# A change to a kernel

A Trainium2 kernel in raw Bass. Each change is traced through the code before it is run; then its result is given, and at the end why.

## The inputs

From the reference program:

~~~python
D_MODEL = 2048
BATCH = 1
SEQ = 256
DEPTH = 2
GRID_W = 64
CTX_LEN = 256
ROPE_THETA = 10000.0
Q_BLOCK = 128
LN_EPS = 1e-6
RMS_EPS = 1e-6
A_HEADS = 8
A_Q_LORA = 768
A_KV_LORA = 512
A_NOPE = 128
A_ROPE = 64
A_V = 128
A_SCALE = (A_NOPE + A_ROPE) ** -0.5
B_HEADS = 8
B_KV_HEADS = 2
B_GROUP = B_HEADS // B_KV_HEADS
B_HEAD_DIM = 128
B_SCALE = B_HEAD_DIM ** -0.5
A_WIDTH = A_HEADS * A_V
B_WIDTH = B_HEADS * B_HEAD_DIM
ATTN_WIDTH = A_WIDTH + B_WIDTH
ATTN_IN = A_Q_LORA + A_KV_LORA + A_ROPE + B_WIDTH + 2 * B_KV_HEADS * B_HEAD_DIM + ATTN_WIDTH
C_EXPAND = 2
C_WIDTH = C_EXPAND * D_MODEL
C_GROUPS = 16
C_GROUP_DIM = C_WIDTH // C_GROUPS
N_EVEN = (DEPTH + 1) // 2
N_ODD = DEPTH // 2
DEEPNORM_ALPHA = (2.0 * DEPTH) ** 0.25
DEEPNORM_BETA = (8.0 * DEPTH) ** -0.25
DEPTH_2 = 1
CHUNK = 64
D_MIX = D_MODEL
D_CONV = D_MIX // 2
D_SSM = D_MIX - D_CONV
CONV_WIDTH = 31
SSM_GROUP = 16
SSM_GROUPS = D_SSM // SSM_GROUP
SSM_STATE = 64
N_MEM = 256
MEM_HEADS = 4
EPS = 1e-6
def setup_inputs(seed=0):
    out = dict(first_inputs(seed))
    for name, value in second_inputs(seed + 1).items():
        if name != "x":
            out[name + "_2"] = value
    return out
def setup_inputs(seed=0):
    import zlib
    import numpy as np
    out = dict(_drawn_inputs(seed))
    spreads = {}
    factors = {'ctx': 7.685,
     'c_ctx': 4.068,
     'ada_b': 8.0,
     'ln_b': 3.04,
     'wq_b': 7.668,
     'q_lora_norm': 8.0,
     'kv_lora_norm': 8.0,
     'wkv_b': 3.464,
     'q_norm_b': 8.0,
     'k_norm_b': 8.0,
     'conv_ln_b_2': 4.048,
     'ssm_lam_re_2': 64.0,
     'norm_mem_g_2': 8.0,
     'mem_norm_g_2': 6.256,
     'norm_ffn_g_2': 8.0,
     'peer_w_q_2': 2.935,
     'peer_keys_2': 2.911,
     'peer_u_2': 3.246,
     'peer_v_2': 2.948}
    for name, (base, spread) in spreads.items():
        noise = np.random.default_rng([zlib.crc32(name.encode()), seed]).standard_normal(out[name].shape)
        drawn = base * np.exp(spread * noise) if base else spread * noise
        out[name] = __import__('jax').numpy.asarray(drawn.astype(out[name].dtype))
    for name, factor in factors.items():
        out[name] = (out[name] * factor).astype(out[name].dtype)
    return out
~~~

## The kernel

This version passes the check below. Parts that the changes do not touch are left out, as marked.

~~~python
from contextlib import ExitStack
import numpy as np
import concourse.bass as bass
from concourse import mybir
F32 = mybir.dt.float32
F32R = mybir.dt.float32r
U32 = mybir.dt.uint32
ACT = mybir.ActivationFunctionType
ALU = mybir.AluOpType
AX_X = mybir.AxisListType.X
P = 128
D = 2048
KD = D // P
SEQ = 256
NT = SEQ // P
EPS = 1e-6
ALPHA = (2.0 * 2) ** 0.25
Q_LORA, KV_LORA, ROPE_A, HEADS, HD = 768, 512, 64, 8, 128
KV_HEADS = 2
A_SCALE = (HD + ROPE_A) ** -0.5
B_SCALE = HD ** -0.5
# ... lines 22 to 26 left out
PAD = TAPS - 1
# ... lines 28 to 34 left out
HH = 2
# ... lines 36 to 52 left out
class Signal:
    def __init__(self, c, name, by=1):
        self.c, self.sem, self.by, self.value = c, c.ctx.enter_context(c.nc.semaphore(name)), by, 0
    def after(self, *names):
        self.value += self.by
        for name in names:
            assert name not in self.c.moments, name
            self.c.moments[name] = (self.sem, self.value)
        return self.sem
# ... lines 62 to 64 left out
        self.side, self.rate, self.owed = [], 1, 0.0
    def wait_ge(self, *moments):
        for m in moments:
            if m is None:
                continue
            if isinstance(m, Signal):
                sem, value = m.sem, m.value
            else:
                while m not in self.c.moments:
                    self.c.stuck[self.name] = m
                    yield None
                sem, value = self.c.moments[m]
            if self.passed.get(sem.name, 0) < value:
                self.eng.wait_ge(sem, value)
                self.passed[sem.name] = value
    def aside(self, n=None):
        if n is None:
            self.owed += self.rate
            n = int(self.owed)
            self.owed -= n
            if not n:
                return
        left = n or -1
        while self.side and left:
            for step in self.side[0]:
                if step:
                    left -= 1
                    break
                yield None
            else:
                self.side.pop(0)
# ... lines 96 to 99 left out
    def __init__(self, name, W, n0, n1, kc=8, starts=None, every=None, width=512, tiles=NT, rate=None, per=1, by_load=None):
        self.name, self.W, self.n0, self.n1, self.kc = name, W, n0, n1, kc
        self.tiles, self.rate, self.by_load = tiles, rate, by_load
        self.K = W.shape[0] // P
        self.blocks = [(n, min(width, n1 - n)) for n in starts or range(n0, n1, width)]
        self.chunks = list(range(0, self.K, kc))
# ... lines 106 to 114 left out
class Core:
    def __init__(self, nc, ctx, I, out):
        self.nc, self.ctx, self.I, self.out = nc, ctx, I, out
        self.moments, self.stuck = {}, {}
# ... lines 119 to 126 left out
        self.arena = self.sb("arena", [P, ARENA])
# ... lines 128 to 132 left out
        self.unit_kept, self.units, self.unit_next, self.unit_of = None, 2 * RING, 0, {}
# ... lines 134 to 136 left out
        self.lin = Banks([self.ps(f"lin{i}") for i in range(4)])
        self.aux_all = self.ctx.enter_context(nc.psum_tensor("aux", [P, 4 * 512], F32))
        self.aux = Banks([self.aux_all[:, i * 512:(i + 1) * 512] for i in range(4)])
        self.bank = {}
        self.ring_in = [Signal(self, f"ring_in{i}", 16) for i in range(2 * RING)]
        self.pe_full = Signal(self, "pe_bank_full")
        self.pe_used = Signal(self, "pe_weights_used")
        self.v_out = Signal(self, "dve_evicted")
# ... lines 145 to 147 left out
        self.a_out = Signal(self, "act_evicted")
# ... lines 149 to 151 left out
        self.ident = self.sb("ident", [P, P])
# ... lines 153 to 180 left out
        self.conv_rows = nc.dram_tensor("conv_rows", (D_CONV, SEQ + STEPS * STACK), F32, kind="Internal").ap()
        self.phases = nc.dram_tensor("phases", (S_TILES // S_BATCH, P, 2 * S_BATCH * SEQ), F32, kind="Internal").ap()
    def sb(self, name, shape, dt=F32):
# ... lines 184 to 205 left out
    def slot(self, load, *shape):
        n = 1
        for s in shape:
            n *= s
        ap = self.flat[:, self.unit_of[load] * UNIT:self.unit_of[load] * UNIT + n]
        return ap.rearrange("p (a b) -> p a b", a=shape[0]) if len(shape) == 2 else ap
    def col(self, name, j=None):
        a, w = COLS[name]
        return self.colpack[:, a:a + w] if j is None else self.colpack[:, a + j:a + j + 1]
# ... lines 215 to 227 left out
def sp_slot(c, load, units=2, at=None):
# ... lines 229 to 239 left out
    c.unit_of[load] = i
# ... lines 241 to 250 left out
        for ch in L.chunks:
# ... lines 252 to 259 left out
def pe_bank(c, banks, key):
    i = banks.next
    banks.next = (i + 1) % len(banks.banks)
    if banks.holder[i] is not None:
        yield from c.pe.wait_ge(("free", banks.holder[i]))
    banks.holder[i] = key
    c.bank[key] = banks.banks[i]
    return banks.banks[i]
# ... lines 268 to 273 left out
        for ch in L.chunks:
# ... lines 275 to 282 left out
                names += [("used", load)] if t == tiles[-1] else []
# ... lines 284 to 286 left out
def pe_cols(c, L, rhs, ready=lambda ch: ()):
# ... lines 288 to 292 left out
        for ch in L.chunks:
# ... lines 294 to 326 left out
def v_copy_out(c, key, dst, src):
    yield from c.v.wait_ge(("full", key))
    c.nc.vector.tensor_copy(dst, src()).then_inc(c.v_out.after(("free", key)), 1)
def a_copy_out(c, key, dst, src):
    yield from c.a.wait_ge(("full", key))
    c.nc.scalar.copy(dst, src()).then_inc(c.a_out.after(("free", key)), 1)
def rows_free(L, tiles, n0=None):
    return [("free", (L.name, n, t)) for n, _ in L.blocks for t in tiles]
# ... lines 335 to 341 left out
    load = (L.name, n, k - k % L.kc)
# ... lines 343 to 353 left out
    load = (L.name, n, k - k % L.kc)
# ... lines 355 to 370 left out
def pe_split_rows(c, L, x_names, lhs, x_turn=None, at={}, sums=1):
# ... lines 372 to 396 left out
                names += [("used", ("parts", L.name))] if t == L.tiles - 1 and i == L.last else []
# ... lines 398 to 403 left out
def pe_split_cols(c, L, x_name, rhs, x_turn=None, before=None, at={}):
# ... lines 405 to 440 left out
def pe_wide_cols(c, L, x_name, both, x_turn=None, at={}, hi_at=0):
# ... lines 442 to 473 left out
def a_first_halves(c, L, dst, ready=lambda b: (), func=None):
    def out(b):
        n, w = L.blocks[b]
        cols = [(j, dst((n - L.n0) // P + j)) for j in range(w // P)]
# ... lines 478 to 491 left out
            c.nc.vector.tensor_tensor(x, x, c.bank[key][:, SEQ:2 * SEQ], ALU.add).then_inc(c.v_out.after(("free", key)), 1)
    return out
class Job:
    def __init__(self, L, out, x_part=None, side=(), end=None, at={}):
        self.L, self.out, self.x_part, self.side, self.end, self.at = L, out, x_part, side, end, at
# ... lines 497 to 499 left out
    blocks = [(job, i) for job in jobs for i in range(job.L.last + 1)]
# ... lines 501 to 506 left out
        L = job.L
# ... lines 508 to 533 left out
    for load in c.parts_after:
# ... lines 535 to 541 left out
    for key, ks in turn_banks(name, nk, nt):
        yield from c.pe.wait_ge(*(ready(ks[0]) if callable(ready) else ready))
        bank = yield from pe_bank(c, c.aux, key)
# ... lines 545 to 551 left out
def turned(c, key, a, nt, f=P):
    return c.bank[key][0:f, a * nt * P:(a + 1) * nt * P]
def v_turn_out(c, name, dst, nk, nt, gain=None, shift=None, f=P):
    for b, (key, ks) in enumerate(turn_banks(name, nk, nt)):
# ... lines 556 to 567 left out
def a_turn_out(c, name, dst, nk, nt, gain=None, shift=None, f=P):
    for b, (key, ks) in enumerate(turn_banks(name, nk, nt)):
# ... lines 570 to 572 left out
        for a, k in enumerate(ks):
# ... lines 574 to 578 left out
            else:
                ins = c.nc.scalar.activation(dst(k), src, ACT.Identity, bias=shift(k), scale=gain(k))
        ins.then_inc(c.a_out.after(("free", key)), 1)
def turn_free(name, nk, nt):
    return [("free", key) for key, _ in turn_banks(name, nk, nt)]
def v_rstd(c, name, dst, src, mul, tmp, free=()):
# ... lines 585 to 603 left out
def v_row_moments(c, name):
    yield from c.v.wait_ge(c.v_step)
    for t in range(NT):
        ins = c.nc.vector.bn_aggr(c.mv[:, t, :], c.bn[:, t, :, :].rearrange("p a b -> p (a b)"))
# ... lines 608 to 610 left out
def v_layer_norm(c, name, src, dst):
    for t in range(NT):
        for j in range(4):
            ins = c.nc.vector.bn_stats(c.bn[:, t, j, :], src(t)[:, j * 512:(j + 1) * 512])
# ... lines 615 to 622 left out
def a_layer_norm(c, name, src, dst):
    yield from a_rstd(c, name, st_tmp(c, NT))
    yield from c.a.wait_ge(("bias", name))
    for n in range(0, D, 512):
        s = slice(n, n + 512)
        c.nc.scalar.activation(dst(1)[:, s], src(1)[:, s], ACT.Identity, bias=c.st[:, 40:41],
                               scale=c.st[:, 1:2]).then_inc(c.a_step.after(("normed", name, 1, n)), 1)
# ... lines 630 to 651 left out
def a_rms_rows(c, name, src, dst):
    yield from c.a.wait_ge(("rstd", name))
    for n in range(0, D, 512):
        s = slice(n, n + 512)
        c.nc.scalar.activation(dst(1)[:, s], src(1)[:, s], ACT.Identity,
                               scale=c.st[:, 1:2]).then_inc(c.a_step.after(("normed", name, 1, n)), 1)
def v_spread(c, name, col, dst, ready):
    for b in range(4):
        yield from c.v.wait_ge(*(ready if b == 0 else [("full", ("spread", name, b - 1))]))
        for j in range(4):
            ins = c.nc.vector.tensor_scalar(c.diag[:, j, :], c.ident[:, :], col[:, b * 4 + j:b * 4 + j + 1], None, ALU.mult)
        ins.then_inc(c.v_step.after(("diag", name, b)), 1)
        yield True
        key = ("spread", name, b)
        yield from c.v.wait_ge(("full", key))
        c.nc.vector.tensor_copy(dst[:, b * 512:(b + 1) * 512], c.bank[key][:, :]).then_inc(c.v_out.after(("free", key)), 1)
# ... lines 668 to 671 left out
        key = ("spread", name, b)
        bank = yield from pe_bank(c, c.aux, key)
# ... lines 674 to 714 left out
def v_modulated(c, layer, n):
    key, j = ("mod", layer, n), n // P
    yield from c.v.wait_ge(("full", key))
    m = c.mod[:, layer, j:j + 4, 0]
    scale = D <= n < 2 * D
# ... lines 720 to 728 left out
        key = ("mod", layer, n)
        bank = yield from pe_bank(c, c.aux, key)
# ... lines 731 to 747 left out
    act(t1, th, ACT.Sin, scale=0.5).then_inc(step.after(("ph", "sin")), 1)
def v_phases(c):
# ... lines 750 to 773 left out
    for out, x0, x1, op in ((t1, t1, t1, ALU.mult), (cs, t1, None, None), (t0, c.rho[:, :], cs, ALU.mult),
# ... lines 775 to 779 left out
        if out is cs:
            ins = vs(cs, x0, -2.0, 1.0, ALU.mult, ALU.add)
        elif op is None:
            ins = c.nc.vector.reciprocal(out, x0)
        elif isinstance(x1, float):
            ins = vs(out, x0, x1, None, op)
        else:
            ins = vt(out, x0, x1, op)
# ... lines 788 to 838 left out
MOD_WIDTH = 1024
# ... lines 840 to 845 left out
        self.L = Lin("mem_v_gap%d" % i, c.I["w_kv_mem_2"][0], n, n + GAP_WIDTH, kc=4, width=GAP_WIDTH)
# ... lines 847 to 861 left out
        key = (G.L.name, n, t)
# ... lines 863 to 871 left out
class MemoryInputs:
    def __init__(self, c):
        self.rows = c.ring[:, 0, :].rearrange("p (t d) -> p t d", t=NT)
        self.keys = c.at(16 * K1, KEY_STAGES * 2, SEQ)
        self.T, self.T_flat = c.at(24 * K1, KD, SEQ), c.at(24 * K1, KD * SEQ)
        parts = c.at_r(20 * K1, 2 * KD * SEQ)
        self.mem_both = parts.rearrange("p (a x) -> p a x", a=2)
        self.parts = [parts[:, 0:KD * SEQ], parts[:, KD * SEQ:]]
# ... lines 880 to 890 left out
def beside_memory():
    mods = [[("mod", b, i) for i in range(MOD_LOADS)] for b in range(MOD_BLOCKS)]
    beside = [[("norm", 0, i) for i in range(6)],
# ... lines 894 to 917 left out
    nc, pe, X = c.nc, c.pe, c.mem_in
# ... lines 919 to 947 left out
def v_mod_weights(c):
    nc, X = c.nc, c.mem_in
# ... lines 950 to 953 left out
    for w in range(2):
        ins = nc.vector.tensor_copy(X.cv[:, :, w], c.cv[:, w, :])
    ins.then_inc(c.v_mod.after("cv"), 1)
def v_beside(c):
    nc, v, X = c.nc, c.v, c.mem_in
    copied, added = mod_due(1), mod_due(3)
    for n, s in enumerate(beside_memory()):
# ... lines 961 to 973 left out
        if s[0] == "part" and s[1:4:2] == (0, 0):
# ... lines 975 to 977 left out
            for k in (4 * q + j for j in ks):
                x = c.attn.xT[0][:, k * SEQ:(k + 1) * SEQ]
                ins = nc.vector.tensor_scalar(x, x, c.mod[:, 0, 16 + k, 0:1], c.mod[:, 0, k, 0:1], ALU.mult, ALU.add)
            ins.then_inc(c.v_out.after(("shifted", q, 1)), 1)
        if s[0] == "part" and s[1:4:2] == (1, 0):
# ... lines 983 to 985 left out
            for j, k in enumerate(ks):
                k += 4 * q
                ins = nc.vector.tensor_scalar(c.attn.xT[w][:, k * SEQ:(k + 1) * SEQ], turned(c, key, j, NT),
# ... lines 989 to 993 left out
def v_modulated_both(c, b):
    key, j, n = ("mod0_cols", b), b * MOD_WIDTH // P, MOD_WIDTH // P
    yield from c.v.wait_ge(("full", key))
    m, scale = c.mod[:, 0, j:j + n, :], b * MOD_WIDTH >= D
# ... lines 998 to 1004 left out
    name, X = INPUTS[w], c.mem_in
# ... lines 1006 to 1014 left out
    name, X = INPUTS[w], c.mem_in
# ... lines 1016 to 1024 left out
def a_beside(c):
    nc, a, X = c.nc, c.a, c.mem_in
    for s in beside_memory():
# ... lines 1028 to 1039 left out
        if s[0] == "part":
            _, w, q, i = s
            name, xT = INPUTS[w], c.attn.xT[w]
            if w == 0 and i == 0:
                key, ks = turn_banks((name, q), 4, NT)[0]
                yield from a.wait_ge(("free", key), *[("modulated", b) for b in range(2 * D // MOD_WIDTH)])
                for k in (4 * q + j for j in ks):
                    x = xT[:, k * SEQ:(k + 1) * SEQ]
                    ins = nc.scalar.activation(x, x, ACT.Identity, bias=c.mod[:, 0, k, w:w + 1], scale=c.mod[:, 0, 16 + k, w:w + 1])
# ... lines 1049 to 1052 left out
            elif w and i == 0:
                key, ks = turn_banks((name, q), 4, NT)[i]
                yield from a.wait_ge(("full", key), *[("modulated", b) for b in range(2 * D // MOD_WIDTH)])
                for j, k in enumerate(ks):
                    k += 4 * q
                    ins = nc.scalar.activation(xT[:, k * SEQ:(k + 1) * SEQ], turned(c, key, j, NT), ACT.Identity,
# ... lines 1059 to 1069 left out
    sp.side = [sp_beside(c)]
# ... lines 1071 to 1080 left out
    pe, X = c.pe, c.mem_in
# ... lines 1082 to 1086 left out
    pe.side, pe.owed = [pe_beside(c)], 0.0
# ... lines 1088 to 1092 left out
    v, X = c.v, c.mem_in
# ... lines 1094 to 1101 left out
    v.side, v.owed = [v_beside(c)], 0.0
# ... lines 1103 to 1108 left out
def a_mem(c):
    a, nc, X = c.a, c.nc, c.mem_in
# ... lines 1111 to 1120 left out
    for q in range(4):
        key, ks = banks[2 * q + 1]
        yield from a.wait_ge(("full", key))
        for i, k in enumerate(ks):
            ins = nc.scalar.activation(X.T[:, k, :], turned(c, key, i, NT), ACT.Identity, scale=c.col("memn_g", k))
# ... lines 1126 to 1131 left out
    a.side, a.owed = [a_beside(c)], 0.0
# ... lines 1133 to 1159 left out
    yield from a_jobs(c, [Job(LK, keys_step, x_part, end=lambda: store_keys(len(LK.blocks) - 1)), Job(LV, out)])
# ... lines 1161 to 1179 left out
        self.parts = [[x_parts[:, 0:KD * SEQ], x_parts[:, KD * SEQ:]], [c.at_r((8 + 4 * a) * K1, KD * SEQ) for a in range(2)]]
# ... lines 1181 to 1199 left out
        self.qT = c.at(13 * K1, HEADS, SEQ)
# ... lines 1201 to 1228 left out
SLOT_STEPS, HEAD_STEPS = 5, 3
# ... lines 1230 to 1232 left out
    sp, X = c.sp, c.attn
    sp.owed = 0.0
    for L in X.lins:
# ... lines 1236 to 1249 left out
    nc, pe, X = c.nc, c.pe, c.attn
# ... lines 1251 to 1295 left out
        key = ("ka", 2 * g + h)
        bank = yield from pe_bank(c, c.lin, key)
# ... lines 1298 to 1303 left out
        key = ("va", g, t)
        bank = yield from pe_bank(c, c.lin, key)
# ... lines 1306 to 1314 left out
        key = ("scores", h, t)
        bank = yield from pe_bank(c, c.lin, key)
# ... lines 1317 to 1326 left out
        key = ("probT", h, t)
        bank = yield from pe_bank(c, c.aux, key)
# ... lines 1329 to 1334 left out
    key = ("mix", h)
    bank = yield from pe_bank(c, c.aux, key)
# ... lines 1337 to 1342 left out
        mm = c.nc.tensor.matmul(bank[:, 0:SEQ], v, X.probT(n)[:, k, :], start=(k == 0), stop=(k == 3))
# ... lines 1344 to 1349 left out
    S = sin.unsqueeze(1).broadcast_to([P, heads, half])
# ... lines 1351 to 1365 left out
    nc, v, X, step = c.nc, c.v, c.attn, c.v_step
# ... lines 1367 to 1386 left out
    nc, v, X, step = c.nc, c.v, c.attn, c.v_step
# ... lines 1388 to 1520 left out
def v_scores(c, X, n):
    h = head(n)
    scale = A_SCALE if h < HEADS else B_SCALE
# ... lines 1524 to 1565 left out
def a_attention(c):
    nc, a, X, step = c.nc, c.a, c.attn, c.a_step
    loaded = Signal(c, "qk_norm_in", 16)
# ... lines 1569 to 1626 left out
def a_exp(c, X, n):
    h = head(n)
    scale = A_SCALE if h < HEADS else B_SCALE
# ... lines 1630 to 1783 left out
def a_part_turn(c, name, x, hi, gain=None, shift=None):
    def part(q):
# ... lines 1786 to 1788 left out
        yield from c.a.wait_ge(*turn_free((name, q), 4, NT))
        a_high_of_x(c, name, q, x, hi)
    return part
def pe_transform(c, X):
    yield from c.pe.wait_ge(("dft", "in"))
    for b in range(KD // 2):
# ... lines 1795 to 1801 left out
        mm.then_inc(c.pe_full.after(("full", key)), 1)
        yield True
    yield from idle(TRANSFORM_STEPS - KD // 2)
def v_transform(c, X):
# ... lines 1806 to 1808 left out
    for b in range(KD // 2):
        q, key = b // 2, ("f_F", b)
        F = X.F[:, q % 2, :]
        yield from v.wait_ge(("full", key))
        for a in range(2):
            o = (b % 2 * 2 + a) * SEQ
            ins = nc.vector.tensor_scalar(F[:, o:o + SEQ], c.bank[key][:, a * SEQ:(a + 1) * SEQ],
                                          c.mod[:, 1, 16 + 2 * b + a, 0:1], None, ALU.mult)
        ins.then_inc(c.v_out.after(("free", key)), 1)
# ... lines 1818 to 1841 left out
def pe_channels(c, X, b):
    nc = c.nc
    for g in (2 * b, 2 * b + 1):
# ... lines 1845 to 1856 left out
        mm.then_inc(c.pe_full.after(("full", key)), 1)
# ... lines 1858 to 1861 left out
def v_channels(c, X, g):
# ... lines 1863 to 1869 left out
    nc.vector.tensor_tensor(y[:, :, 0:SIDE + 2:SIDE + 1], y[:, :, 0:SIDE + 2:SIDE + 1], even[:, :, 0:SIDE + 2:SIDE + 1],
                            ALU.mult).then_inc(c.v_out.after(("free", key)), 1)
# ... lines 1872 to 1910 left out
def a_cols_act(c, L, dst, func):
    def out(b):
        n, w = L.blocks[b]
        for j in range(0, w // P, 2):
            key = (L.name, n, j)
            yield from c.a.wait_ge(("full", key))
            c.nc.scalar.activation(dst((n - L.n0) // P + j), pairs(c.bank[key][:, :]), func).then_inc(
                c.a_out.after(("free", key)), 1)
    return out
def v_fourier(c):
# ... lines 1921 to 1926 left out
    def spread():
        yield from v.wait_ge(("used", ("parts", X.u_lin.name)))
# ... lines 1929 to 1940 left out
def a_fourier(c):
    nc, a, X = c.nc, c.a, c.fourier
    loaded = Signal(c, "dft_in", 16)
    nc.scalar.dma_start(X.dft, c.I["dft"].rearrange("(t p) n -> p t n", p=P)).then_inc(loaded.after(("dft", "in")), 16)
# ... lines 1945 to 1965 left out
class Mixer:
# ... lines 1967 to 2012 left out
    def cols(self, a, k):
        if a == 0:
            return self.hi[:, k * SEQ:(k + 1) * SEQ]
        return self.lo[k // 8][:, k % 8 * SEQ:(k % 8 + 1) * SEQ]
# ... lines 2017 to 2043 left out
def sp_stack(c, X, j0):
    place, first, n = ROW_GROUPS[j0]
    loaded = Signal(c, f"conv_rows{j0}", 16)
# ... lines 2047 to 2054 left out
def sp_mixer(c):
# ... lines 2056 to 2072 left out
    yield from c.sp.wait_ge(("used", last_load(L)))
# ... lines 2074 to 2083 left out
def pe_sums_in_turn(c, key, x, ready):
    bank = yield from pe_bank(c, c.aux, key)
    for j in range(NC):
        yield from c.pe.wait_ge(*ready(j))
        mm = c.nc.tensor.matmul(bank[:, 0:SEQ], c.mean[:, :], x[:, j, :], start=(j == 0), stop=(j == NC - 1))
        if j == NC - 1:
            mm.then_inc(c.pe_full.after(("full", key)), 1)
        yield True
def pe_state_inputs(c, X, k, j0):
# ... lines 2093 to 2103 left out
    mm.then_inc(c.pe_full.after(("full", ("bu", k, j0)), *names), 1)
def pe_states_out(c, X, k):
# ... lines 2106 to 2114 left out
    mm.then_inc(c.pe_full.after(("full", key), *names), 1)
# ... lines 2116 to 2134 left out
def pe_conv(c, X, j):
# ... lines 2136 to 2139 left out
    for g in range(STEPS):
        chunk = 2 * j + g // 4
        yield from pe.wait_ge(("tap", chunk))
        for i in range(4):
            mm = c.nc.tensor.matmul(bank[32 * i:32 * i + 32, 0:SEQ], X.taps[chunk][:, i, g % 4, :],
                                    rows[:, i, STACK * g:STACK * g + SEQ], start=(g == 0), stop=(g == STEPS - 1),
                                    skip_group_check=True)
        if g == STEPS - 1:
            mm.then_inc(c.pe_full.after(("full", ("conv", j)), ("used", ("conv_rows", j))), 1)
        if g % 4 == 3:
            yield from pe.aside(1)
def g_taps(c, X, chunk):
    cols = tap_columns(c, chunk)
    for i in range(4):
        ins = c.nc.gpsimd.tensor_tensor(X.taps[chunk][:, i, :, :], c.ident32[:, :].unsqueeze(1).broadcast_to([P, 4, 32]),
                                        cols[:, i, :].unsqueeze(2).broadcast_to([P, 4, 32]), ALU.mult)
    ins.then_inc(c.g_step.after(("tap", chunk)), 1)
    yield None
def a_taps(c, X, chunk):
    late = chunk + LATE_CHUNKS - len(X.taps)
    yield from c.a.wait_ge(("free", ("ys", 2 * late + 1)) if late >= 0 else ("used", ("parts", X.u_lin.name)))
    cols = tap_columns(c, chunk)
    for i in range(4):
        for g in range(4):
            ins = c.nc.scalar.activation(X.taps[chunk][:, i, g, :], c.ident32[:, :], ACT.Copy, scale=cols[:, i, g:g + 1])
    ins.then_inc(c.a_step.after(("tap", chunk)), 1)
# ... lines 2166 to 2204 left out
def pe_row_sums(c, name, x):
# ... lines 2206 to 2212 left out
    mm.then_inc(c.pe_full.after(("full", key)), 1)
# ... lines 2214 to 2299 left out
def v_mixer(c):
# ... lines 2301 to 2315 left out
    def conv_out(b):
# ... lines 2317 to 2320 left out
        else:
            for i in range(2):
                j = 2 * (b - 1) + 2 * i
                yield from v.wait_ge(("free", (L.name, n, 2 * i)), ("free", (L.name, L.blocks[b - 1][0], 2 * i)))
                cols = X.cpad[:, j:j + 2, PAD:PAD + SEQ]
                vt(cols, cols, pairs(X.sg[:, i, :]), ALU.mult).then_inc(step.after(("cpad", j // 2)), 1)
# ... lines 2327 to 2380 left out
def a_mixer(c):
    nc, a, X, step = c.nc, c.a, c.mixer, c.a_step
    U, L = X.u_lin, X.c_lin
    loaded = Signal(c, "s5_c_in", 16)
    a.side, a.owed = [], 0.0
    yield from a.wait_ge(("H", "post", 1))
    nc.scalar.activation(c.mean[:, :], c.ones[:, :], ACT.Copy, scale=1.0 / D_CONV).then_inc(step.after("mean"), 1)
    nc.scalar.dma_start(X.C.rearrange("p a b h -> p (a b h)"), c.I["s5_c"]).then_inc(loaded.after(("s5_c", "in")), 16)
# ... lines 2389 to 2396 left out
    def cols_out(b):
# ... lines 2398 to 2402 left out
        else:
            for i in range(2):
                key = (L.name, n, 2 * i)
                yield from a.wait_ge(("full", key), ("cpad", i) if b == 3 else None)
                nc.scalar.activation(X.sg[:, i, :], c.bank[key][:, :], ACT.Sigmoid).then_inc(c.a_out.after(("free", key)), 1)
    yield from a_jobs(c, [Job(U, states_out, x_part, at={1: lambda b: nothing() if b else a_gap_values_out(c, c.fourier.G)})])
    def conv_out(j):
        key = ("conv", j)
        yield from a.wait_ge(("full", key))
        nc.scalar.activation(X.convT[:, j, :], c.bank[key][:, 0:SEQ], ACT.Identity, bias=c.col("conv_b", j)).then_inc(
# ... lines 2413 to 2433 left out
    def conv_silu(half):
        for k in range(4 * half, 4 * half + 4):
            yield from a.wait_ge(("conv_normed", k // 2))
            nc.scalar.activation(X.convT[:, k, :], X.cen[:, k, :], ACT.Silu, bias=c.col("conv_ln_b", k),
                                 scale=c.col("conv_ln_g", k)).then_inc(
                step.after(*([("conv_silu", half)] if k % 4 == 3 else [])), 1)
    def high(q):
        g = GROUP_NORMS[q // 2][1]
        yield from a.wait_ge(("conv_silu", q) if q < 2 else ("gated", q - 2))
        for k in range(4 * q, 4 * q + 4):
            s = slice(k * SEQ, (k + 1) * SEQ)
            nc.scalar.activation(X.y_hi[:, s], X.y[:, s], ACT.Copy, scale=c.col(g, k % NC)).then_inc(
# ... lines 2446 to 2519 left out
def pe_ffn_rows(c):
    H, L = c.memory.H, c.memory.L
    return pe_part_turn(c, "ffn_x", lambda t: H[:, t, :], lambda k: added(L, k // 4))
def v_ffn_rows(c, q):
    X = c.experts
    return v_turn_out(c, ("ffn_x", q), lambda k: X.cols(4 * q + k), 4, NT, gain=lambda k: c.col("ffn_g", 4 * q + k))
def a_ffn_rows(c, q):
    X = c.experts
    return a_turn_out(c, ("ffn_x", q), lambda k: X.cols(4 * q + k), 4, NT, gain=lambda k: c.col("ffn_g", 4 * q + k))
def v_ffn_gained(c, q):
    X, L = c.experts, c.memory.L
    n, w = L.blocks[q]
    yield from c.v.wait_ge(("ffn_g", "in"), *added(L, q))
    for t in range(NT):
        c.nc.vector.tensor_tensor(X.hn[:, t, n:n + w], X.H[:, t, n:n + w], X.g_row[:, n:n + w], ALU.mult).then_inc(
            c.v_step.after(("ffn_gained", q, t)), 1)
# ... lines 2536 to 2541 left out
def a_mem_rows(c):
    X = c.memory
    return a_part_turn(c, "mem_x", X.x, X.hr[0], gain=lambda k: c.col("mem_g", k))
# ... lines 2545 to 2552 left out
def sp_memory(c):
    L = c.memory.L
    yield from sp_weights(c, c.memory.q_lin)
    loaded = Signal(c, "ffn_g_in", 16)
    for i, (n, w, ch) in enumerate((n, w, ch) for n, w in L.blocks for ch in L.chunks):
        yield from sp_load(c, (L.name, n, ch), L.src(n, w, ch), L.kc, w, units=L.units)
        if i == 3:
# ... lines 2560 to 2565 stand in the diff
    yield from g.wait_ge(*MEM_STORED, ("memv", "gap", 0), ("memv", "gap", 1), ("low", "mem_x", 3))
    c.nc.gpsimd.dma_start(X.KT, c.memk).then_inc(keys.after(("keys", "back")), 16)
    c.nc.gpsimd.dma_start(X.VV, c.memv).then_inc(values.after(("values", "back")), 16)
def pe_memory(c):
    nc, pe, X, KH = c.nc, c.pe, c.memory, c.memory.KH
    turn = only(3, 2, pe_mem_rows(c))
    def scores(h):
        yield from pe.wait_ge(("keys", "back"), ("free", (X.q_lin.name, X.q_lin.blocks[2 * h + 1][0], 1)))
        key = ("mem_scores", h)
        bank = yield from pe_bank(c, c.aux, key)
        for t in range(NT):
            for k in range(KH):
                mm = nc.tensor.matmul(bank[:, t * SEQ:(t + 1) * SEQ], X.qT[:, h * KH + k, t * P:(t + 1) * P],
                                      X.KT[:, h * KH + k, :], start=(k == 0), stop=(k == KH - 1))
        mm.then_inc(c.pe_full.after(("full", key)), 1)
    def turn_probs(h):
        key = ("mem_probT", h)
        bank = yield from pe_bank(c, c.aux, key)
# ... lines 2584 to 2588 left out
        mm.then_inc(c.pe_full.after(("full", key)), 1)
    def mix(h):
        yield from pe.wait_ge(("free", ("mem_probT", h)), ("values", "back"))
        for j in range(0, KH, 2):
# ... lines 2593 to 2599 left out
            mm.then_inc(c.pe_full.after(("full", key)), 1)
# ... lines 2601 to 2604 left out
def v_memory(c):
# ... lines 2606 to 2614 left out
    def largest(h):
# ... lines 2616 to 2620 left out
        for t in range(NT):
            yield from v.wait_ge(("mem_max", h, t), ("mem_x", "scale"))
# ... lines 2623 to 2652 left out
def a_memory(c):
# ... lines 2654 to 2656 left out
    def exponentials(h):
        key = ("mem_scores", h)
        for t in range(NT):
            yield from a.wait_ge(("mem_bias", h, t))
            names = [("mem_exp", h, t)] + ([("free", key)] if t == NT - 1 else [])
            nc.scalar.activation(X.prob[:, h % 2, t, :], c.bank[key][:, t * SEQ:(t + 1) * SEQ], ACT.Exp,
                                 bias=tmp(h, t)[:, 1:2], scale=X.scale[:, t:t + 1], accum_out=tmp(h, t)[:, 2:3]).then_inc(
                c.a_out.after(*names), 1)
    def mixed_out(h):
        key = ("mem_out", h, 0)
        yield from a.wait_ge(("full", key))
        nc.scalar.copy(X.oT[:, h * KH:h * KH + 2, :], pairs(c.bank[key][:, :])).then_inc(c.a_out.after(("free", key)), 1)
# ... lines 2669 to 2682 left out
class Experts:
    def __init__(self, c):
# ... lines 2685 to 2716 left out
        self.gate_skip = small[:, 14, 0:HH * TOPK]
# ... lines 2718 to 2724 left out
        self.buf_of = {}
        self.tables = (c.I["peer_u_2"][0], c.I["peer_v_2"][0])
        self.sums, self.added, self.diag_holder = {}, None, {}
    def diag_of(self, t, k):
        return sum(1 for j in range(k) if on_pe(t, j)) % 4
# ... lines 2730 to 2736 stand in the diff
WEIGHTS_BEHIND = 4
NO_ROW = 4 * E_KEYS * E_KEYS
def gather_order():
    scored = [(t, 0, k) for t in range(NT) for k in range(E_SLOTS)]
    added = [(t, 1, k) for t in range(NT) for k in range(E_SLOTS)]
    order = scored[:LAG]
    for n in range(len(added)):
        order.append(added[n])
# ... lines 2745 to 2756 left out
    return (done[0], done[2] // TOPK) if done in last else None
def choice_at(t, k):
    n = t * GROUPS + k // (HH * TOPK) + 1
    i = k % (HH * TOPK)
    if n == NT * GROUPS or i % 2 or i // 2 > 9:
# ... lines 2762 to 2767 stand in the diff
    return x.rearrange("p (h k) -> p h k", h=E_HEADS)
def sp_experts(c):
    sp, X = c.sp, c.experts
    for L in X.q_lins:
        yield from sp_weights(c, L)
    loaded, stored = Signal(c, "final_g_in", 16), Signal(c, "out_stored", 16)
    yield from sp.wait_ge(("used", last_load(X.q_lins[-1])))
    c.nc.sync.dma_start(X.f_row, c.I["final_norm_g_2"].partition_broadcast(P)).then_inc(loaded.after(("final_g", "in")), 16)
    for t in range(NT):
        for half in range(2):
            s = slice(half * D // 2, (half + 1) * D // 2)
            yield from sp.wait_ge(("out", t, half))
            c.nc.sync.dma_start(c.out[0, t * P:(t + 1) * P, s], X.H[:, t, s]).then_inc(
# ... lines 2781 to 2787 stand in the diff
        r = slice(sd * E_HALF, (sd + 1) * E_HALF)
        for h in range(n):
# ... lines 2790 to 2802 stand in the diff
            b = (h0 % HH + j) * P
            for k in range(L.kc):
                mm = c.nc.tensor.matmul(bank[:, j * SEQ:(j + 1) * SEQ], wt[:, k, b:b + P], X.cols(ch + k),
                                        start=(ch + k == 0 and j == 0), stop=(ch + k == L.K - 1), skip_group_check=True)
        names = [("full", ("query", h0))] if ch == L.chunks[-1] else []
        names += [("used", load)] if (h0 + n) % HH == 0 else []
        if names:
# ... lines 2810 to 2818 stand in the diff
        if h == HH:
            yield from pe_choose(c, X, 0, h)
    for t, h in X.later[1:]:
        yield from pe_choose(c, X, t, h)
    for n, (t, table, k) in enumerate(ORDER):
        if table == 0:
            continue
        if k == PE_ROWS[0]:
            X.sums[t] = []
            for b in range(4):
                bank = yield from pe_bank(c, c.lin, ("rows", t, b))
                X.sums[t].append(bank)
        if on_pe(t, k):
# ... lines 2832 to 2837 left out
            mm.then_inc(c.pe_full.after(("row_used", t, 1, k), *names), 1)
# ... lines 2839 to 2866 left out
def v_choose(c, X, t, h0, n=HH):
# ... lines 2868 to 2873 left out
    if (t, h0) in X.sc_of:
        yield from v.wait_ge(("scores", t, h0))
# ... lines 2876 to 2900 left out
    for f, sd, e in ((X.pif, 0, X.e1), (X.pjf, 1, X.e2)):
        for h in range(n):
            vt(X.eq[:, h], by_head(f)[:, h0 + h, :].unsqueeze(2).broadcast_to([P, TOPK, TOPK]), iota, ALU.is_equal).then_inc(
# ... lines 2904 to 2919 left out
    vt(gt, th, th[:, :, 0:1].broadcast_to([P, n, TOPK]), ALU.subtract).then_inc(step.after(("logits", t, h0)), 1)
    yield from v.wait_ge(("exps", t, h0))
# ... lines 2922 to 2932 left out
        nc.vector.tensor_copy(X.idx[:, t, ks], X.idxf[:, ks]).then_inc(step.after(*chosen), 1)
def a_choose(c, X, t, h0, n=HH):
    ks = slice(h0 * TOPK, (h0 + n) * TOPK)
    yield from c.a.wait_ge(("logits", t, h0))
    c.nc.scalar.activation(X.g[:, t, ks], X.g[:, t, ks], ACT.Exp, scale=X.rs[:, t:t + 1]).then_inc(c.a_step.after(("exps", t, h0)), 1)
# ... lines 2938 to 2952 stand in the diff
        due = weights_at(n)
        if due is not None:
            yield from v_weights(c, X, *due)
        if table == 0:
            yield from v_scored(c, X, t, k)
# ... lines 2958 to 2966 stand in the diff
            yield from v.wait_ge(("got", t, 1, k), X.added)
            if added_alone(t, k):
                yield from v.wait_ge(("row_used", t, 0, E_SLOTS - 1))
            added = c.aux_all[:, :] if added_alone(t, k) and k < LAST_DVE_ROW else X.H[:, t, :]
            nc.vector.scalar_tensor_tensor(out=added, in0=X.buf_of[t, 1, k], scalar=X.act[:, t, k:k + 1],
                                           in1=X.sum_at, op0=ALU.mult, op1=ALU.add).then_inc(
                c.v_out.after(("row_used", t, 1, k)), 1)
# ... lines 2974 to 3004 left out
def v_scored(c, X, t, k):
# ... lines 3006 to 3012 left out
    c.nc.vector.tensor_tensor_reduce(out=product, in0=buf, in1=hn, scale=1.0, scalar=0.0, op0=ALU.mult,
                                     op1=ALU.add, accum_out=X.act[:, t, k:k + 1]).then_inc(
        c.v_out.after(("row_used", t, 0, k)), 1)
def v_finish(c, X, t):
    nc, v, step = c.nc, c.v, c.v_step
    yield from v.wait_ge(("full", ("rows", t)), X.added)
    for b in range(4):
        s = slice(b * 512, (b + 1) * 512)
        nc.vector.tensor_tensor(X.H[:, t, s], X.H[:, t, s], X.sums[t][b][:, :], ALU.add).then_inc(
            c.v_out.after(("free", ("rows", t, b))), 1)
    yield from v_rms(c, ("out", t), (("out", t), "squares"), range(t, t + 1))
    yield from v.wait_ge(("final_g", "in"))
    for half in range(2):
        s = slice(half * D // 2, (half + 1) * D // 2)
        nc.vector.scalar_tensor_tensor(out=X.H[:, t, s], in0=X.H[:, t, s], scalar=c.st[:, t:t + 1], in1=X.f_row[:, s],
# ... lines 3028 to 3040 stand in the diff
        yield from a_copy_out(c, ("query", h), X.qT[:, h:h + HH, :], lambda: pairs(c.bank[("query", h)][:, :]))
        if h == HH:
            yield from a_key_scores(c, X, 0, h)
    for t, h in X.later[1:]:
        yield from a_key_scores(c, X, t, h)
    yield from a_hn_up(c, X, 0, [("free", key) for key in c.aux.holder])
    for n, (t, table, k) in enumerate(ORDER):
# ... lines 3048 to 3050 left out
        if table == 0:
            choice = choice_at(t, k)
            if choice is not None and choice[2] == 9:
                yield from a_choose(c, X, choice[0], choice[1] * HH)
            if k % TOPK == TOPK - 1:
                yield from a.wait_ge(("cubic", t, h))
                nc.scalar.activation(X.tanh, X.cube, ACT.Tanh, scale=(2.0 / 3.141592653589793) ** 0.5).then_inc(
# ... lines 3058 to 3061 left out
        if on_pe(t, k):
# ... lines 3063 to 3065 left out
            nc.scalar.activation(c.diag[:, q, :], c.ident[:, :], ACT.Copy, scale=X.act[:, t, k:k + 1]).then_inc(
# ... lines 3067 to 3073 left out
def a_key_scores(c, X, t, h0):
    out = X.sc_of[t, h0].rearrange("p (h s) n -> p h s n", s=2)
    if (t, h0) == X.later[-1]:
        yield from c.a.wait_ge(("idx", 0, HH - 1))
    for sd in range(2):
        key = ("key_scores", t, h0, sd)
        yield from c.a.wait_ge(("full", key))
        c.nc.scalar.copy(out[:, :, sd, :], c.bank[key][:, 0:HH * E_KEYS].rearrange("p (a b) -> p a b", a=HH)).then_inc(
            c.a_step.after(("free", key), *([("scores", t, h0)] if sd else [])), 1)
def a_hn_up(c, X, t, before):
    yield from c.a.wait_ge(*before)
    for b in range(4):
        c.nc.scalar.copy(c.aux_all[:, b * 512:(b + 1) * 512], X.hn[:, t, b * 512:(b + 1) * 512]).then_inc(
            c.a_step.after(*([("hn_up", t)] if b == 3 else [])), 1)
def last_load(L):
    return (L.name, L.blocks[-1][0], L.chunks[-1])
# ... lines 3090 to 3097 stand in the diff
            holder.pop(c.unit_of[(L.name, L.n0, ch)], None)
            holder[c.unit_of[(L.name, L.n0, ch)]] = ("used", (L.name, L.n0, ch))
    early, late = [q for q in range(len(X.bufs)) if q not in holder], list(holder)
    order = late + early
    for n, (t, table, k) in enumerate(ORDER):
# ... lines 3103 to 3245 left out
~~~

## The check

Each version is built for the chip and then run in the instruction-level simulator with its race detector on. The run must end, and the outputs must be finite and agree with the reference within bounds. A version can fail by a data race, a semaphore race, a deadlock, NaN or inf, wrong values, a read of memory that it has not written, or a refusal by the build. The simulator fills memory that was never written with NaN and refuses most reads of bytes that still belong to an earlier tile.

## Change 1, to the kernel above

~~~diff
--- before.py
+++ after.py
@@ -2560,6 +2560,7 @@
             yield from c.sp.wait_ge(("used", ("parts", c.memory.q_lin.name)))
             c.nc.sync.dma_start(c.experts.g_row, c.I["norm_ffn_g_2"][0].partition_broadcast(P)).then_inc(
                 loaded.after(("ffn_g", "in")), 16)
+            c.nc.sync.dma_start(c.experts.keys, c.I["keysT"]).then_inc(loaded.after(("keys", "in")), 16)
 def g_memory(c):
     g, X = c.g, c.memory
     values, keys = Signal(c, "mem_values_back", 16), Signal(c, "mem_keys_back", 16)
@@ -2730,7 +2731,13 @@
     def cols(self, k):
         return self.x[:, k * SEQ:(k + 1) * SEQ]
     def parts_turned(self, ch):
-        return [key for q in (ch // 4, ch // 4 + 1) for key in turn_free(("ffn_x", q), 4, NT)]
+        return [key for q in (ch // 4, ch // 4 + 1) for t in range(NT) for key in self.rows_turned(q, t)]
+    def rows_turned(self, q, t):
+        if q < KD // 4 - 1:
+            return turn_free(("ffn_x", q), 4, NT)
+        return [("free", ("last_rows", t, pair)) for pair in range(2)]
+    def queries_out(self, h, t):
+        return ("free", ("query", h) if h else ("query", 0, t))
 LAG = 2 * TOPK
 PE_ROWS = (1, 2, 3, 4, 5, 6, 7)
 PE_ROWS_ALONE = (0, 2, 5)
@@ -2762,6 +2769,8 @@
         return None
     return n // GROUPS, n % GROUPS, i // 2
 FIRST_ROUNDS = 2
+FIRST_CHOICE = 4
+CHOICE_STEPS = 8
 def halves(x):
     return x.rearrange("p (h s k) -> p h s k", h=E_HEADS, s=2)
 def by_head(x):
@@ -2781,7 +2790,7 @@
                 stored.after(("out", "stored", t, half)), 16)
     yield from sp.wait_ge(("out", "stored", NT - 1, 1))
 def pe_choose(c, X, t, h0, n=HH):
-    yield from c.pe.wait_ge(("keys", "in"), *[("free", ("query", h)) for h in range(h0, h0 + n) if h < HH or h % HH == 0])
+    yield from c.pe.wait_ge(("keys", "in"), *[X.queries_out(h, t) for h in range(h0, h0 + n) if h < HH or h % HH == 0])
     for sd in range(2):
         key = ("key_scores", t, h0, sd)
         bank = yield from pe_bank(c, c.aux, key)
@@ -2790,13 +2799,48 @@
             mm = c.nc.tensor.matmul(bank[:, h * E_KEYS:(h + 1) * E_KEYS], X.qT[r, h0 + h, t * P:(t + 1) * P],
                                     X.keys[r, h0 + h, :], start=True, stop=True, skip_group_check=True)
         mm.then_inc(c.pe_full.after(("full", key)), 1)
-def pe_queries(c, X, h0, n, beside=None):
+def pe_last_rows(c, X, t):
+    L = c.memory.L
+    yield from c.pe.wait_ge(("free", (L.name, L.blocks[-1][0], t)))
+    for pair in range(2):
+        key = ("last_rows", t, pair)
+        bank = yield from pe_bank(c, c.aux, key)
+        for a in range(2):
+            k = KD - 4 + 2 * pair + a
+            mm = c.nc.tensor.transpose(bank[:, a * P:(a + 1) * P], X.H[:, t, k * P:(k + 1) * P], c.ident[:, :])
+        mm.then_inc(c.pe_full.after(("full", key)), 1)
+def v_last_rows(c, X, t):
+    key = ("last_rows", t, 0)
+    yield from c.v.wait_ge(("full", key))
+    for a in range(2):
+        k = KD - 4 + a
+        ins = c.nc.vector.tensor_scalar(X.cols(k)[:, t * P:(t + 1) * P], c.bank[key][:, a * P:(a + 1) * P], c.col("ffn_g", k),
+                                        None, ALU.mult)
+    ins.then_inc(c.v_out.after(("free", key)), 1)
+def a_last_rows(c, X, t):
+    key = ("last_rows", t, 1)
+    yield from c.a.wait_ge(("full", key))
+    for a in range(2):
+        k = KD - 2 + a
+        ins = c.nc.scalar.activation(X.cols(k)[:, t * P:(t + 1) * P], c.bank[key][:, a * P:(a + 1) * P], ACT.Identity,
+                                     scale=c.col("ffn_g", k))
+    ins.then_inc(c.a_out.after(("free", key)), 1)
+def pe_first_queries(c, X, t, at={}):
+    pe, L, key = c.pe, X.q_lins[0], ("query", 0, t)
+    bank = yield from pe_bank(c, c.lin, key)
+    for k in range(L.K):
+        load = (L.name, L.n0, k - k % L.kc)
+        if k in at:
+            yield from at[k]
+        yield from pe.wait_ge(("in", load), *X.rows_turned(k // 4, t))
+        mm = c.nc.tensor.matmul(bank[:, 0:P], c.slot(load, L.kc, HH * P)[:, k % L.kc, 0:P], X.cols(k)[:, t * P:(t + 1) * P],
+                                start=(k == 0), stop=(k == L.K - 1), skip_group_check=True)
+    mm.then_inc(c.pe_full.after(("full", key)), 1)
+def pe_queries(c, X, h0, n):
     pe, L = c.pe, X.q_lins[h0 // HH]
     bank = yield from pe_bank(c, c.lin, ("query", h0))
     for ch in L.chunks:
         load = (L.name, L.n0, ch)
-        if ch == L.chunks[-1] and beside is not None:
-            yield from beside
         yield from pe.wait_ge(("in", load), *X.parts_turned(ch))
         wt = c.slot(load, L.kc, HH * P)
         for j in range(n):
@@ -2810,9 +2854,12 @@
             mm.then_inc(c.pe_full.after(*names), 1)
 def pe_experts(c):
     nc, pe, X = c.nc, c.pe, c.experts
-    last_rows = pe_ffn_rows(c)(KD // 4 - 1)
-    for h in range(HH):
-        yield from pe_queries(c, X, h, 1, None if h else last_rows)
+    yield from pe_first_queries(c, X, 0, {4: pe_last_rows(c, X, 0)})
+    yield from pe_last_rows(c, X, 1)
+    yield from pe_choose(c, X, 0, 0, 1)
+    yield from pe_first_queries(c, X, 1)
+    for h in range(1, HH):
+        yield from pe_queries(c, X, h, 1)
         yield from pe_choose(c, X, 0, h, 1)
     for h in range(HH, E_HEADS, HH):
         yield from pe_queries(c, X, h, HH)
@@ -2938,15 +2985,16 @@
 def v_experts(c):
     nc, v, X, step = c.nc, c.v, c.experts, c.v_step
     vt = nc.vector.tensor_tensor
-    yield from v_ffn_rows(c, KD // 4 - 1)
-    yield from v_ffn_gained(c, KD // 4 - 1)
+    yield from v_last_rows(c, X, 0)
     yield from v_rms(c, "ffn_x", ("y_mem", "squares"))
     nc.vector.tensor_copy(X.rs, c.st[:, 0:NT]).then_inc(step.after(("ffn_x", "scale")), 1)
-    for h in range(HH):
-        if h == 0:
-            yield from v_copy_out(c, ("query", h), X.qT[:, h, :], lambda: c.bank[("query", h)][:, 0:SEQ])
-        v.side = [v_choose(c, X, 0, h, 1)]
-        yield from v.aside(0)
+    yield from v_copy_out(c, ("query", 0, 0), X.qT[:, 0, 0:P], lambda: c.bank[("query", 0, 0)][:, 0:P])
+    yield from v_last_rows(c, X, 1)
+    v.side = [v_choose(c, X, 0, 0, 1)]
+    yield from v.aside(FIRST_CHOICE)
+    yield from v_ffn_gained(c, KD // 4 - 1)
+    v.side += [v_choose(c, X, 0, h, 1) for h in range(1, HH)]
+    yield from v.wait_ge(("ffn_gained", KD // 4 - 1, NT - 1))
     for n, (t, table, k) in enumerate(ORDER):
         if (table, k) == (1, 0):
             X.sum_at = X.H[:, t, :]
@@ -2958,9 +3006,9 @@
             if k % TOPK == TOPK - 1:
                 yield from v_cubic(c, X, t, k // TOPK)
             choice = choice_at(t, k)
-            if choice is not None:
-                if choice[2] == 0:
-                    v.side = [v_choose(c, X, choice[0], choice[1] * HH)]
+            if choice is not None and choice[2] == 0:
+                v.side.append(v_choose(c, X, choice[0], choice[1] * HH))
+            if choice is not None or (t == 0 and k < CHOICE_STEPS):
                 yield from v.aside(1)
             continue
         if not on_pe(t, k):
@@ -3028,13 +3076,14 @@
                                        op0=ALU.mult, op1=ALU.mult).then_inc(step.after(("out", t, half)), 1)
 def a_experts(c):
     nc, a, X = c.nc, c.a, c.experts
-    loaded = Signal(c, "keys_in", 16)
-    nc.scalar.dma_start(X.keys, c.I["keysT"]).then_inc(loaded.after(("keys", "in")), 16)
-    yield from a_ffn_rows(c, KD // 4 - 1)
+    yield from a_last_rows(c, X, 0)
     yield from a_rstd(c, "ffn_x", st_tmp(c, NT))
-    yield from a.wait_ge(("ffn_gained", KD // 4 - 1, NT - 1), ("ffn_x", "scale"))
+    yield from a_last_rows(c, X, 1)
+    yield from a.wait_ge(("ffn_gained", 0, NT - 1))
+    yield from a_copy_out(c, ("query", 0, 1), X.qT[:, 0, P:SEQ], lambda: c.bank[("query", 0, 1)][:, 0:P])
     for h in range(1, HH):
         yield from a_copy_out(c, ("query", h), X.qT[:, h, :], lambda: c.bank[("query", h)][:, 0:SEQ])
+    yield from a.wait_ge(("ffn_gained", KD // 4 - 1, NT - 1), ("ffn_x", "scale"))
     for h in range(HH):
         yield from a_choose(c, X, 0, h, 1)
     for h in range(HH, E_HEADS, HH):
@@ -3090,8 +3139,10 @@
 def g_experts(c):
     g, X = c.g, c.experts
     got = [Signal(c, f"gather{i}", 16) for i in range(len(X.bufs))]
-    yield from g.wait_ge(("used", last_load(c.memory.L)), ("used", ("parts", c.memory.L.name)),
-                         ("in", last_load(X.q_lins[-1])))
+    yield from g.wait_ge(("used", last_load(c.memory.L)), ("used", ("parts", c.memory.L.name)))
+    while last_load(X.q_lins[-1]) not in c.unit_of:
+        c.stuck["g"] = last_load(X.q_lins[-1])
+        yield None
     holder = {}
     for L in X.q_lins:
         for ch in L.chunks:
~~~

### Trace

1. Hunks in order.
- `sp_memory`: a second DMA on `loaded` (semaphore `ffn_g_in`), filling `c.experts.keys`, named `("keys","in")`.
- `Experts`: `parts_turned` goes through `rows_turned`; `queries_out` names the query-0 frees per tile.
- Constants `FIRST_CHOICE` and `CHOICE_STEPS`.
- `pe_choose`: waits on `queries_out`.
- New `pe_last_rows`, `v_last_rows`, `a_last_rows` (aux banks, `X.cols(12..15)`) and `pe_first_queries` (lin bank, 128 columns); `pe_queries` loses `beside`.
- `pe_experts`: new order.
- `v_experts`: last rows, copy of query (0,0), asides moved, side list appended to.
- `a_experts`: the keys DMA and its own semaphore `keys_in` go; query (0,1) copy is added.
- `g_experts`: the wait `("in", last_load(X.q_lins[-1]))` becomes a build-time poll of `c.unit_of`.

2. Semaphore values in `sp_memory`. `Signal(c, "ffn_g_in", 16)` starts at 0. `loaded.after(("ffn_g","in"))` makes the value 16 and records (sem, 16). The new line, `loaded.after(("keys","in"))`, makes it 32 and records (sem, 32). Both sit under `if i == 3`, one directly behind the other on `nc.sync`. No wait of the sync engine on `("ffn_g","in")` stands between them, so both transfers can be in flight.

3. Who waits on 16? `v_ffn_gained` does: `yield from c.v.wait_ge(("ffn_g", "in"), *added(L, q))`, then reads `X.g_row[:, n:n + w]`. Could something other than all of the g_row transfer's increments satisfy 16? The Trainium skill's DMA page says a transfer's +16 is made of per-engine +1 writes, that completion is not FIFO per issuing engine, and that two DMAs in flight on one semaphore can satisfy the first wait before the first transfer has landed. For example, 15 increments from g_row and 1 from keys reach 16 with one share of g_row still missing. For k below 16 the sequencer also writes 16 − k at once. Sharing one queue does not order the two transfers' increments.

4. Could another part of that wait close the hole? `added(L, q)` names frees of the memory output rows. Those follow matmuls on L's loads, whose arrival is counted on `ring_in` semaphores, not on `ffn_g_in`. The ring loads after i == 3 are other DMAs on other semaphores. So nothing printed shows g_row's full completion ordered before the first read, at q = 0. The old code had one DMA on `ffn_g_in` and one on `keys_in`. `g_memory` likewise splits `values` and `keys` into two Signals. This place stays open in the print: the wait for 16 can be met by different increments unless Vector already knows that g_row has landed.

5. `("keys","in")` at 32 in `pe_choose`: 32 needs every increment of both transfers, so it is exact. Destination `c.experts.keys`: its address is in left-out lines. It is now written during the memory phase, behind only `("used", ("parts", q_lin))`. Whether an earlier tenant is still live there cannot be decided from the print.

6. Aux banks for the last rows. `pe_last_rows(0)` takes two banks and `pe_last_rows(1)` two more; then key_scores (0,0,sd) reuse the first two. `("free",("last_rows",0,0))` comes from `v_last_rows` and `("free",("last_rows",0,1))` from `a_last_rows`. Both are issued first on their engines, so there is no cycle. Columns: pair 0 gives k = 12, 13 (vector), pair 1 gives 14, 15 (scalar), each with gain `ffn_g`, k. All four columns for tile t are written before `rows_turned(3, t)` passes.

7. `pe_first_queries` for t = 0. k = 0..3 wait on turns q = 0; at k = 4 the transposes are issued; k = 12 waits for both `last_rows` frees. The bank is accumulated with start only at k = 0, and its interleaved transposes go to other banks. Output [128,128] is copied by vector to `qT[:,0,0:P]` for t = 0 and by scalar to `qT[:,0,P:SEQ]` for t = 1. Weights stay until `("used", load)`, which `pe_queries(1)` posts since (1+1) % 2 == 0.

8. Deadlock over the choose order. PE `pe_choose(0,0,1)` waits for `("free",("query",0,0))`, which vector posts after `v_last_rows(0)` and `v_rms`. Neither needs a later PE step than `pe_last_rows(0)`. Vector then waits for `last_rows` (1,0), which PE issues before `pe_choose`. Scalar waits for `("ffn_gained",0,NT-1)`, posted earlier. For t = 1, `queries_out(0,1)` is `("query",0,1)`, which scalar frees, and `queries_out(1,1)` is `("query",1)`, freed by `a_copy_out`. Every name has a writer.

9. Scalar's `a_choose` waits for logits of h = 0. Vector reaches them within `aside(4)` or the later ones. Between them `v_ffn_gained(3)` needs only `added`. Scalar's wait for `("ffn_gained",3,1)` is met without scalar's choice, unless the fourth aside step already waits for exps. Those steps lie in left-out lines, so only a conditional doubt is left.

10. `g_experts`: the poll ends once the sync engine has recorded the last query load. The late buffers then take `("used", ...)` per unit as holders, and each `used` implies its load arrived. For buffers outside the ring's last loads, the retained waits cover L and its parts.

11. Weighing. The certain structural fault is the semaphore `ffn_g_in`, shared by two unordered DMAs with a wait at the intermediate value 16. It is present on every schedule and is met as vector starts `v_ffn_gained(0)`. The unseen place of `keys` could add a data race, but nothing printed shows it. Forecast: the race detector should stop the run on the semaphore.

Verdict before the run: it fails with a semaphore race (chance of passing: 13 in 100).

### Result

The version passed the check. It also gave the right result on a Trainium2 chip.

## Why change 1 passed

A near version failed with a data race:

~~~text
RaceCondition: Single-core race (core 0)
READ(arena) without proper synchronization with prior op WRITE(arena) which is DVE instruction #2506, but this READ is only synchronized with DVE instructions through #2505.
Prior Instruction I-22369 : DVE TensorTensor wait:S[dve_evicted]>=304 out=[dt.float32@arena_set+5632:[[30720, 128], [1, 512]]] in=[dt.float32@arena_set+1536:[[30720, 128], [1, 512]], dt.float32@arena_set+13824:[[30720, 128], [1, 512]]] op=AluOpType.mult  update:S[dve_step]++1
[cut]
~~~

From that version to this one:

~~~diff
--- before.py
+++ after.py
@@ -2771,5 +2771,5 @@
 FIRST_ROUNDS = 2
 FIRST_CHOICE = 4
-HEAD_STEPS = 8
+CHOICE_STEPS = 8
 def halves(x):
     return x.rearrange("p (h s k) -> p h s k", h=E_HEADS, s=2)
@@ -2995,4 +2995,5 @@
     yield from v_ffn_gained(c, KD // 4 - 1)
     v.side += [v_choose(c, X, 0, h, 1) for h in range(1, HH)]
+    yield from v.wait_ge(("ffn_gained", KD // 4 - 1, NT - 1))
     for n, (t, table, k) in enumerate(ORDER):
         if (table, k) == (1, 0):
@@ -3008,5 +3009,5 @@
             if choice is not None and choice[2] == 0:
                 v.side.append(v_choose(c, X, choice[0], choice[1] * HH))
-            if choice is not None or (t == 0 and k < HEAD_STEPS):
+            if choice is not None or (t == 0 and k < CHOICE_STEPS):
                 yield from v.aside(1)
             continue
~~~

The weakest place is `X.hn` between its last write and its first reads on the same engine. `v_ffn_gained(c, KD // 4 - 1)` writes the last 512 columns with a multiply that increments `c.v_step`. `v_scored` later reads `hn` as `in1`.

Before the change, `yield from v.aside(0)` ran each first choice to its end after those writes. Each choice waits for `("exps", t, h0)`. Scalar posts that only after waiting for `("ffn_gained", KD // 4 - 1, NT - 1)`, so Vector was ordered behind its own writes.

The change spreads the choices over the row loop, moves `v_ffn_gained(c, KD // 4 - 1)` behind `v_rms`, and loses that cover. `yield from v.wait_ge(("ffn_gained", KD // 4 - 1, NT - 1))` before the loop restores it.

The near version lacks this line. It also calls its constant `HEAD_STEPS`, which rebinds the name set in `SLOT_STEPS, HEAD_STEPS = 5, 3`; the rename adds no wait, so the added line is the one that orders this write before later Vector reads. Its message names a DVE multiply of width 512 that updates `dve_step`, #2506, with the read synchronized only through #2505. That shape fits `v_ffn_gained`. The reader is cut off and is likely `v_scored`.

The rule comes from the message and from the Trainium skill's VectorE page: a later Vector instruction reading an earlier one's output needs a semaphore wait or an explicit drain, because program order and the automatic DRAIN do not make the read safe.

The two DMAs on `ffn_g_in` were accepted by the checker. That acceptance does not establish their safety on a chip.

The trace in hindsight. Step 11 went wrong: "present on every schedule". Steps 2 to 4 show only that some increments of the keys transfer might fill the count of 16. On a chip that needs g_row's last share to land later than those increments and after `added(L, 0)` is met. This was never shown.

The pass shows the checker did not object here. The DMA page still warns of this sharing, and the passing version contains it. One right chip run alone does not show such sharing to be safe.

No step visited the added `yield from v.wait_ge(("ffn_gained", KD // 4 - 1, NT - 1))`. Step 9 used that moment only for Scalar. Comparing the removed `v.aside(0)` with the new `aside(FIRST_CHOICE)` and `aside(1)` would have shown which Vector read lost its cover, and that this line closes it.

Step 9's conditional doubt about a fourth step reaching the wait for exps did not come true.

To carry over. When work that used to run to its end between a Vector write and a Vector read is spread out or moved, check that a semaphore wait on that write still precedes the read. Rank a DMA semaphore shared by transfers in flight together as a possible hazard when a wait takes less than their total, and check whether the waiting engine already knows the first transfer complete.
